# A change to a kernel

A Trainium2 kernel in Tile. Each change is traced through the code before it is run; then its result is given, and at the end why.

## The inputs

From the reference program:

~~~python
D_MODEL = 1024
BATCH = 1
SEQ = 2048
DEPTH = 1
HEAD_DIM = 64
HEADS_PER_GROUP = 8
DILATION_GROUPS = ((128, 1), (512, 4), (2048, 16))
N_GROUPS = len(DILATION_GROUPS)
ATTN_QKV_WIDTH = N_GROUPS * HEADS_PER_GROUP * HEAD_DIM
ATTN_OUT_WIDTH = HEADS_PER_GROUP * HEAD_DIM
BAND_BLOCK = 128
ROPE_THETA = 10000.0
LRU_WIDTH = 1024
LRU_BLOCKS = 16
LRU_BLOCK_WIDTH = LRU_WIDTH // LRU_BLOCKS
CONV_WIDTH = 4
LRU_C = 8.0
N_BRANCHES = 2
SPLIT_SIZES = (ATTN_QKV_WIDTH, ATTN_QKV_WIDTH, ATTN_QKV_WIDTH, ATTN_OUT_WIDTH,
               LRU_WIDTH, LRU_WIDTH, N_BRANCHES * D_MODEL)
IN_WIDTH = sum(SPLIT_SIZES)
SPLIT_POINTS = [int(v) for v in np.cumsum(SPLIT_SIZES)[:-1]]
DEEPNORM_ALPHA = (2.0 * DEPTH) ** 0.25
DEEPNORM_BETA = (8.0 * DEPTH) ** -0.25
LN_EPS = 1e-5
NEG_INF = -1e30
kernel_name = "hybrid_dilated_attn_rglru_deepnorm"
~~~

The reference program's inputs, by name, type and shape:

~~~text
x: float32 [1, 2048, 1024]
w_in: float32 [1, 1024, 9216]
b_in: float32 [1, 9216]
conv_w: float32 [1, 4, 1024]
conv_b: float32 [1, 1024]
lru_wr: float32 [1, 16, 64, 64]
lru_br: float32 [1, 1024]
lru_wi: float32 [1, 16, 64, 64]
lru_bi: float32 [1, 1024]
lru_lambda: float32 [1, 1024]
w_attn_proj: float32 [1, 512, 1024]
w_lru_proj: float32 [1, 1024, 1024]
w_out: float32 [1, 1024, 1024]
b_out: float32 [1, 1024]
ln_gain: float32 [1, 1024]
ln_bias: float32 [1, 1024]
~~~

## The kernel

This version passes the check below.

~~~python
from contextlib import ExitStack
import concourse.bass as bass
import concourse.tile as tile
from concourse import mybir
from concourse.masks import make_identity
from concourse._compat import with_exitstack
F32 = mybir.dt.float32
F32R = mybir.dt.float32r
AF = mybir.ActivationFunctionType
ALU = mybir.AluOpType
PSUM = bass.MemoryType.PSUM
DRAM = bass.MemoryType.DRAM
P = 128
S = 2048
D = 1024
KT = 8
NCH = 4
CH = 512
HP = 4
NEG = 1e30
ALPHA = 2.0 ** 0.25
EPS = 1e-5
FT_Q, FT_K, FT_V = 0, 12, 24
FT_GA, FT_U, FT_GL, FT_MA, FT_MB = 36, 40, 48, 56, 64
@with_exitstack
def hybrid_block_kernel(ctx: ExitStack, tc: tile.TileContext, a: dict, out: bass.AP):
    nc = tc.nc
    sp, act, dve, pool, pe = nc.sync, nc.scalar, nc.vector, nc.gpsimd, nc.tensor
    def flat(t):
        return t.bitcast(F32)
    dram = ctx.enter_context(tc.tile_pool(name="dram", bufs=1, space=DRAM))
    ga_scr = dram.tile([4 * P, S], F32, name="ga_scr")
    o_scr = [dram.tile([S, HP * 132], F32, name=f"o_scr{g}") for g in range(3)]
    at_scr = dram.tile([4 * P, S], F32, name="at_scr")
    hb_scr = dram.tile([D, S], F32, name="hb_scr")
    mg_scr = dram.tile([2 * D, S], F32, name="mg_scr")
    me_scr = dram.tile([D, S], F32, name="me_scr")
    cst = ctx.enter_context(tc.tile_pool(name="cst", bufs=1))
    ident = cst.tile([P, P], F32, name="ident")
    make_identity(nc, ident)
    mask = cst.tile([P, 256], F32, name="mask")
    pool.memset(mask, 0.0)
    pool.affine_select(out=mask[:, 0:P], in_=mask[:, 0:P], pattern=[[1, P]],
                       compare_op=ALU.is_ge, fill=NEG, base=0, channel_multiplier=-1)
    pool.affine_select(out=mask[:, P:256], in_=mask[:, P:256], pattern=[[-1, P]],
                       compare_op=ALU.is_ge, fill=NEG, base=0, channel_multiplier=1)
    b72 = cst.tile([P, 72], F32, name="b72")
    sp.dma_start(b72, a["b_in"])
    bh = cst.tile([P, 72], F32, name="bh")
    dve.tensor_scalar(out=bh, in0=b72, scalar1=0.5, scalar2=None, op0=ALU.mult)
    bq = cst.tile([P, 12], F32, name="bq")
    dve.tensor_scalar(out=bq, in0=b72[:, 0:12], scalar1=-0.125, scalar2=None, op0=ALU.mult)
    lr = cst.tile([P, 8, 8], F32, name="lr")
    sp.dma_start(lr, a["lru_vec"])
    brh = cst.tile([P, 2, 8], F32, name="brh")
    dve.tensor_scalar(out=brh, in0=lr[:, 5:7, :], scalar1=0.5, scalar2=None, op0=ALU.mult)
    sp2 = cst.tile([P, 8], F32, name="sp2")
    def softplus():
        lam = lr[:, 7, :]
        t = [cst.tile([P, 8], F32, name=f"spt{i}") for i in range(4)]
        dve.tensor_scalar(out=t[0], in0=lam, scalar1=-1.0, scalar2=None, op0=ALU.mult)
        dve.tensor_tensor(out=t[1], in0=lam, in1=t[0], op=ALU.min)
        act.activation(t[1], t[1], AF.Exp)
        dve.tensor_scalar(out=t[2], in0=t[1], scalar1=2.0, scalar2=None, op0=ALU.add)
        dve.reciprocal(out=t[2], in_=t[2])
        dve.tensor_tensor(out=t[1], in0=t[1], in1=t[2], op=ALU.mult)
        dve.tensor_tensor(out=t[2], in0=t[1], in1=t[1], op=ALU.mult)
        dve.tensor_scalar(out=t[3], in0=t[2], scalar1=1.0 / 17, scalar2=1.0 / 15, op0=ALU.mult, op1=ALU.add)
        for c in (13, 11, 9, 7, 5, 3, 1):
            dve.tensor_tensor(out=t[3], in0=t[3], in1=t[2], op=ALU.mult)
            dve.tensor_scalar(out=t[3], in0=t[3], scalar1=1.0 / c, scalar2=None, op0=ALU.add)
        dve.tensor_tensor(out=t[3], in0=t[3], in1=t[1], op=ALU.mult)
        dve.tensor_scalar(out=t[0], in0=t[0], scalar1=0.0, scalar2=2.0, op0=ALU.max, op1=ALU.mult)
        dve.scalar_tensor_tensor(out=sp2, in0=t[3], scalar=4.0, in1=t[0], op0=ALU.mult, op1=ALU.add)
    softplus()
    X = ctx.enter_context(tc.tile_pool(name="X", bufs=32))
    w_p = ctx.enter_context(tc.tile_pool(name="w_p", bufs=3))
    rs_p = ctx.enter_context(tc.tile_pool(name="rs_p", bufs=3))
    def big(shape, dt, name):
        return X.tile(shape, dt, name=name, tag="X")
    st12 = ctx.enter_context(ExitStack())
    at_p = st12.enter_context(tc.tile_pool(name="at_p", bufs=1))
    st_ps = ctx.enter_context(ExitStack())
    ps = st_ps.enter_context(tc.tile_pool(name="ps", bufs=2, space=PSUM))
    xh, xl = {}, {}
    def load_x(c, kp):
        h = big([P, 2, CH], F32R, f"xh{c}{kp}")
        l = big([P, 2, CH], F32R, f"xl{c}{kp}")
        j = 4 * c + kp
        r = at_p.tile([P, 2, CH], F32, tag=("q", "k", "cos", "sin")[j % 4], name=f"xr{c}{kp}")
        sp.dma_start(r, a["xT"][:, 2 * kp:2 * kp + 2, c * CH:(c + 1) * CH])
        for k in range(2):
            act.activation(h[:, k], r[:, k], AF.Copy)
            dve.tensor_tensor(out=l[:, k], in0=r[:, k], in1=flat(h[:, k]), op=ALU.subtract)
            xh[c, 2 * kp + k] = h[:, k]
            xl[c, 2 * kp + k] = l[:, k]
    W = {}
    def prep_w(f, half):
        r = w_p.tile([P, 4, P], F32, tag="wr", name=f"wr{f}_{half}")
        sp.dma_start(r, a["w_in"][f, :, 4 * half:4 * half + 4, :])
        h = w_p.tile([P, 4, P], F32R, tag="wh", name=f"wh{f}_{half}")
        l = w_p.tile([P, 4, P], F32R, tag="wl", name=f"wl{f}_{half}")
        act.activation(h, r, AF.Copy)
        pool.tensor_tensor(out=l, in0=r, in1=flat(h), op=ALU.subtract)
        W[f, half] = (h, l)
    order = []
    jobs = {"n": 0}
    late = []
    def defer(lag, fn):
        late.append((jobs["n"] + lag, fn))
    def run_late(final=False):
        while late and (final or late[0][0] <= jobs["n"]):
            late.pop(0)[1]()
    def job(f, c, evac, between=None):
        jobs["n"] += 1
        acc = ps.tile([P, CH], F32, tag="pj", name=f"pj{f}_{c}")
        n = 0
        for half in range(2):
            wh, wl = W[f, half]
            for k in range(4):
                kk = 4 * half + k
                for w, xx in ((wh, xh), (wh, xl), (wl, xh)):
                    pe.matmul(acc, w[:, k, :], xx[c, kk], start=(n == 0), stop=(n == 23))
                    n += 1
                    if n % 8 == 0:
                        if between:
                            between()
                        if n == 8:
                            run_late()
        evac(acc, f, c)
    def rs(name):
        return rs_p.tile([P, CH], F32, tag="rs", name=name)
    def evac_ga(acc, f, c):
        i = f - FT_GA
        t, g = rs(f"gat{i}{c}"), rs(f"gag{i}{c}")
        act.activation(t, acc, AF.Tanh, scale=0.5, bias=bh[:, f:f + 1])
        dve.tensor_scalar(out=g, in0=acc, scalar1=0.5, scalar2=bh[:, f:f + 1], op0=ALU.mult, op1=ALU.add)
        dve.scalar_tensor_tensor(out=g, in0=t, scalar=1.0, in1=g, op0=ALU.add, op1=ALU.mult)
        act.dma_start(ga_scr[i * P:(i + 1) * P, c * CH:(c + 1) * CH], g)
    def evac_mg(acc, f, c):
        i = f - FT_MA
        t = rs(f"mg{i}{c}")
        act.activation(t, acc, AF.Tanh, scale=0.5, bias=bh[:, f:f + 1])
        act.dma_start(mg_scr[i * P:(i + 1) * P, c * CH:(c + 1) * CH], t)
    prep_w(FT_GA, 0)
    load_x(0, 0)
    load_x(0, 1)
    prep_w(FT_GA, 1)
    for j in range(2, 4 * NCH):
        load_x(*divmod(j, 4))
    seq = [FT_GA + i for i in range(4)]
    for hp in range(HP):
        for g in range(3):
            seq += [FT_Q + 4 * g + hp, FT_K + 4 * g + hp, FT_V + 4 * g + hp]
        seq.append(FT_MA + hp)
    for i in range(8):
        seq += [FT_U + i, FT_GL + i]
        seq.append(FT_MA + 4 + i)
    seq += [FT_MB + 4 + i for i in range(4)]
    nxt = {f: (seq[i + 1] if i + 1 < len(seq) else None) for i, f in enumerate(seq)}
    def run_tile(f, evac, between=None):
        for c in range(NCH):
            if c == 2 and nxt[f] is not None:
                prep_w(nxt[f], 0)
            if c == 3 and nxt[f] is not None:
                prep_w(nxt[f], 1)
            job(f, c, evac, between)
    for i in range(4):
        run_tile(FT_GA + i, evac_ga)
    cos = at_p.tile([P, S], F32, tag="cos", name="cos")
    sin = at_p.tile([P, S], F32, tag="sin", name="sin")
    sp.dma_start(cos, a["cos"])
    sp.dma_start(sin, a["sin"])
    qT = at_p.tile([P, S], F32, tag="q", name="qT")
    kT = at_p.tile([P, S], F32, tag="k", name="kT")
    vv = at_p.tile([P, 16, 130], F32, tag="v", name="vv")
    dve.memset(vv[:, :, 0:1], 1.0)
    dve.memset(vv[:, :, 129:130], 1.0)
    cur = {"g": 0}
    tog = {"n": 0}
    def copy_ps(dst, src):
        tog["n"] += 1
        if tog["n"] % 2:
            act.activation(dst, src, AF.Copy)
        else:
            dve.tensor_copy(dst, src)
    def evac_qk(acc, f, c):
        g = cur["g"]
        isq = f < FT_K
        raw, sw = rs(f"raw{f}_{c}"), rs(f"sw{f}_{c}")
        if isq:
            act.activation(raw, acc, AF.Identity, scale=-0.125, bias=bq[:, f:f + 1])
        else:
            act.activation(raw, acc, AF.Identity, bias=b72[:, f:f + 1])
        for b in range(4):
            sp.dma_start(sw[32 * b:32 * b + 32], raw[32 * (b ^ 1):32 * (b ^ 1) + 32])
        cs = slice(c * CH, (c + 1) * CH)
        dve.tensor_tensor(out=raw, in0=raw, in1=cos[:, cs], op=ALU.mult)
        pool.tensor_tensor(out=sw, in0=sw, in1=sin[:, cs], op=ALU.mult)
        dst = (qT if isq else kT)[:, cs]
        dve.tensor_tensor(out=dst, in0=raw, in1=sw, op=ALU.add)
    def evac_v(acc, f, c):
        g = cur["g"]
        vt = rs(f"vt{f}_{c}")
        if g == 2:
            act.activation(vt.rearrange("p (r i) -> p i r", r=16), acc.rearrange("p (i r) -> p i r", r=16),
                           AF.Identity, bias=b72[:, f:f + 1])
        else:
            act.activation(vt, acc, AF.Identity, bias=b72[:, f:f + 1])
        tp = ps.tile([P, 4, P], F32, tag="t", name=f"vtp{f}_{c}", bufs=3)
        for b in range(4):
            if g == 1:
                src = vt.rearrange("p (j r) -> p r j", r=4)[:, b, :]
            else:
                src = vt[:, b * P:(b + 1) * P]
            pe.transpose(tp[:, b, :], src, ident)
        if g < 2:
            copy_ps(vv[:, 4 * c:4 * c + 4, 1:129], tp)
        else:
            for r4 in range(4):
                copy_ps(vv[32 * c:32 * c + 32].rearrange("p (q r) f -> p q r f", r=4)[:, :, r4, 1:129],
                        tp[32 * r4:32 * r4 + 32])
    def attention(hp, g):
        st = {}
        def lhs(t, h, n):
            hs = slice(h * 64, h * 64 + 64)
            if g == 0:
                return t[hs, n * P:(n + 1) * P]
            if g == 1:
                c, r = divmod(n, 4)
                return t[hs, c * CH:(c + 1) * CH].rearrange("p (j r) -> p r j", r=4)[:, r, :]
            return t[hs].rearrange("p (i r) -> p r i", r=16)[:, n, :]
        def prev(n):
            if g == 0:
                return n - 1 if n >= 1 else None
            if g == 1:
                return n - 4 if n >= 4 else None
            return None
        def step_s(n):
            pv = prev(n)
            lo = 0 if pv is not None else P
            s = [ps.tile([P, 256], F32, tag="s", name=f"s{hp}{g}_{n}_{h}", bufs=3) for h in range(2)]
            if n % 2 == 0:
                st["o"] = at_p.tile([P, 2, 132], F32, tag="osb", name=f"osb{hp}{g}_{n}", bufs=2)
            osb = st["o"]
            for h in range(2):
                q = lhs(qT, h, n)
                if pv is None:
                    k = lhs(kT, h, n)
                elif g == 0:
                    k = kT[h * 64:h * 64 + 64, (n - 1) * P:(n + 1) * P]
                else:
                    c, r = divmod(n, 4)
                    k = kT[h * 64:h * 64 + 64, (c - 1) * CH:(c + 1) * CH].rearrange("p (j r) -> p r j", r=4)[:, r, :]
                pe.matmul(s[h][:, lo:256], q, k, start=True, stop=True)
            p = at_p.tile([P, 2, 256], F32, tag="p", name=f"p{hp}{g}_{n}", bufs=3)
            for h in range(2):
                m = osb[:, n % 2, 130 + h:131 + h]
                dve.tensor_tensor_reduce(out=p[:, h, lo:256], in0=s[h][:, lo:256], in1=mask[:, lo:256],
                                         scale=1.0, scalar=3e38, op0=ALU.add, op1=ALU.min, accum_out=m)
                act.activation(p[:, h, lo:256], p[:, h, lo:256], AF.Exp, scale=-1.0, bias=m)
            st["p", n] = (p, lo, osb)
        def step_t(n):
            p, lo, osb = st["p", n]
            pt = ps.tile([P, 4, P], F32, tag="t", name=f"pt{hp}{g}_{n}", bufs=3)
            ptb = at_p.tile([P, 4, P], F32, tag="pt", name=f"ptb{hp}{g}_{n}", bufs=2)
            for h in range(2):
                for x in range(lo // P, 2):
                    pe.transpose(pt[:, 2 * h + x, :], p[:, h, x * P:(x + 1) * P], ident)
            if lo == 0:
                copy_ps(ptb, pt)
            else:
                copy_ps(ptb.rearrange("p (h x) f -> p h x f", x=2)[:, :, 1, :],
                        pt.rearrange("p (h x) f -> p h x f", x=2)[:, :, 1, :])
            st["t", n] = ptb
        def step_v(n):
            p, lo, osb = st.pop(("p", n))
            ptb = st.pop(("t", n))
            o = ps.tile([P, 130], F32, tag="t", name=f"o{hp}{g}_{n}", bufs=3)
            pv = prev(n)
            for h in range(2):
                for x in range(lo // P, 2):
                    kb = n if x else pv
                    pe.matmul(o[:, h * 65:h * 65 + 65], ptb[:, 2 * h + x, :], vv[:, kb, h * 65:h * 65 + 65],
                              start=(x == lo // P), stop=(x == 1))
            copy_ps(osb[:, n % 2, 0:130], o)
            if n % 2:
                dst = o_scr[g][:, hp * 132:(hp + 1) * 132]
                if g == 0:
                    dst = dst[(n - 1) * P:(n + 1) * P].rearrange("(b q) f -> q b f", b=2)
                elif g == 1:
                    c, r = divmod(n - 1, 4)
                    dst = dst[c * CH:(c + 1) * CH].rearrange("(q r) f -> q r f", r=4)[:, r:r + 2]
                else:
                    dst = dst.rearrange("(q r) f -> q r f", r=16)[:, n - 1:n + 1]
                sp.dma_start(dst, osb)
        for n in range(18):
            if n < 16:
                step_s(n)
            if 1 <= n <= 16:
                step_t(n - 1)
            if n >= 2:
                step_v(n - 2)
            yield
    pend = []
    def make_between():
        def between():
            if not pend:
                return
            it = pend[0]
            it[1] += 1
            want = it[2][min(it[1], len(it[2])) - 1]
            while it[3] < want:
                it[3] += 1
                try:
                    next(it[0])
                except StopIteration:
                    pend.pop(0)
                    return
        return between
    between = make_between()
    def drain():
        while pend:
            for _ in pend.pop(0)[0]:
                pass
    for hp in range(HP):
        for g in range(3):
            cur["g"] = g
            run_tile(FT_Q + 4 * g + hp, evac_qk, between)
            drain()
            run_tile(FT_K + 4 * g + hp, evac_qk, between)
            if g == 2:
                run_tile(FT_V + 4 * g + hp, evac_v, between)
                pend.append([attention(hp, g), 0, [min(19, 2 * (i + 1)) for i in range(12)], 0])
                run_tile(FT_MA + hp, evac_mg, between)
            else:
                f = FT_V + 4 * g + hp
                sched = []
                cum = [3, 6, 9, 11, 13, 15, 19]
                last = 0
                for v in cum:
                    for j in range(3):
                        sched.append(last + (v - last) * (j + 1) // 3)
                    last = v
                for c in range(NCH):
                    if c == 2:
                        prep_w(nxt[f], 0)
                    if c == 3:
                        prep_w(nxt[f], 1)
                    job(f, c, evac_v, between)
                    if c == 0:
                        pend.append([attention(hp, g), 0, sched, 0])
    drain()
    def lru_weights(f):
        r = rs_p.tile([P, 2, P], F32, tag="rs", name=f"gwr{f}")
        sp.dma_start(r[:, 0, :], a["wr"][f])
        sp.dma_start(r[:, 1, :], a["wi"][f])
        h = at_p.tile([P, 2, P], F32R, tag="osb", name=f"gwh{f}", bufs=2)
        l = at_p.tile([P, 2, P], F32R, tag="osb", name=f"gwl{f}", bufs=2)
        act.activation(h, r, AF.Copy)
        dve.tensor_tensor(out=l, in0=r, in1=flat(h), op=ALU.subtract)
        return [(h[:, j], l[:, j]) for j in range(2)]
    hst = {}
    def tmp(tag, name, bufs=1, dt=F32):
        return at_p.tile([P, CH], dt, tag=tag, name=name, bufs=bufs)
    def evac_u(acc, f, c):
        i = f - FT_U
        if c == 0:
            hst["ub"] = at_p.tile([P, S + 4], F32, tag="v", name=f"ub{i}")
            dve.memset(hst["ub"][:, 0:3], 0.0)
            hst["gw"] = lru_weights(i)
            hst["h"] = at_p.tile([P, S], F32, tag="q", name=f"h{i}")
        ub, h = hst["ub"], hst["h"]
        act.activation(ub[:, 3 + c * CH:3 + (c + 1) * CH], acc, AF.Identity, bias=b72[:, f:f + 1])
        nm = f"{i}_{c}"
        v = tmp("p", "v" + nm, 3)
        o = c * CH
        dve.tensor_scalar(out=v, in0=ub[:, o:o + CH], scalar1=lr[:, 0, i:i + 1], scalar2=lr[:, 4, i:i + 1],
                          op0=ALU.mult, op1=ALU.add)
        for j in range(1, 4):
            dve.scalar_tensor_tensor(out=v, in0=ub[:, o + j:o + j + CH], scalar=lr[:, j, i:i + 1], in1=v,
                                     op0=ALU.mult, op1=ALU.add)
        vhl = at_p.tile([P, 2, CH], F32R, tag="sin", name="vhl" + nm)
        vh, vl = vhl[:, 0], vhl[:, 1]
        act.activation(vh, v, AF.Copy)
        dve.tensor_tensor(out=vl, in0=v, in1=flat(vh), op=ALU.subtract)
        gw = hst["gw"]
        defer(1, lambda: lru_b(i, c, v, vh, vl, gw, h))
    def lru_b(i, c, v, vh, vl, gw, h):
        nm = f"{i}_{c}"
        o = c * CH
        t = []
        for j in range(2):
            g = ps.tile([P, CH], F32, tag="s", name=f"g{j}{nm}", bufs=3)
            wh, wl = gw[j]
            pe.matmul(g, wh, vh, start=True, stop=False)
            pe.matmul(g, wh, vl, start=False, stop=False)
            pe.matmul(g, wl, vh, start=False, stop=True)
            tt = tmp("pt", f"t{j}{nm}", 2)
            act.activation(tt, g, AF.Tanh, scale=0.5, bias=brh[:, j, i:i + 1])
            t.append(tt)
        tr, ti = t
        dve.scalar_tensor_tensor(out=ti, in0=ti, scalar=1.0, in1=v, op0=ALU.add, op1=ALU.mult)
        act.activation(tr, tr, AF.Tanh, scale=sp2[:, i:i + 1], bias=sp2[:, i:i + 1])
        q = v
        dve.tensor_scalar(out=q, in0=tr, scalar1=1.0, scalar2=None, op0=ALU.add)
        dve.reciprocal(out=q, in_=q)
        act.activation(tr, tr, AF.Sqrt)
        dve.tensor_tensor(out=tr, in0=tr, in1=q, op=ALU.mult)
        dve.tensor_tensor(out=tr, in0=tr, in1=ti, op=ALU.mult)
        dve.tensor_scalar(out=q, in0=q, scalar1=2.0, scalar2=-1.0, op0=ALU.mult, op1=ALU.add)
        dve.tensor_tensor_scan(out=h[:, o:o + CH], data0=q, data1=tr,
                               initial=(0.0 if c == 0 else h[:, o - 1:o]), op0=ALU.mult, op1=ALU.add)
    def evac_gl(acc, f, c):
        i = f - FT_GL
        h = hst["h"]
        o = c * CH
        t, g = rs(f"glt{i}{c}"), rs(f"glg{i}{c}")
        act.activation(t, acc, AF.Tanh, scale=0.5, bias=bh[:, f:f + 1])
        dve.tensor_scalar(out=g, in0=acc, scalar1=0.5, scalar2=bh[:, f:f + 1], op0=ALU.mult, op1=ALU.add)
        dve.scalar_tensor_tensor(out=g, in0=t, scalar=1.0, in1=g, op0=ALU.add, op1=ALU.mult)
        pool.tensor_tensor(out=g, in0=g, in1=h[:, o:o + CH], op=ALU.mult)
        pool.dma_start(hb_scr[i * P:(i + 1) * P, o:o + CH], g)
    def combine(tt):
        rows = slice(tt * P, (tt + 1) * P)
        oc = at_p.tile([P, 3, 4, 132], F32, tag="k", name=f"oc{tt}", bufs=1)
        for g in range(3):
            sp.dma_start(oc[:, g], o_scr[g][rows].rearrange("t (h f) -> t h f", h=4))
        ga = at_p.tile([P, 4, P], F32, tag="cos", name=f"ga{tt}")
        sp.dma_start(ga, ga_scr.rearrange("(h p) t -> p h t", p=P)[:, :, rows])
        mm = oc[:, :, :, 130:132]
        M = at_p.tile([P, 4, 2], F32, tag="cM", name=f"cM{tt}", bufs=1)
        E = at_p.tile([P, 3, 4, 2], F32, tag="cE", name=f"cE{tt}", bufs=1)
        L = at_p.tile([P, 3, 4, 2], F32, tag="cL", name=f"cL{tt}", bufs=1)
        dve.tensor_tensor(out=M, in0=mm[:, 0], in1=mm[:, 1], op=ALU.min)
        dve.tensor_tensor(out=M, in0=M, in1=mm[:, 2], op=ALU.min)
        for g in range(3):
            dve.tensor_tensor(out=E[:, g], in0=M, in1=mm[:, g], op=ALU.subtract)
        act.activation(E, E, AF.Exp)
        for g in range(3):
            dve.tensor_tensor(out=L[:, g, :, 0:1], in0=E[:, g, :, 0:1], in1=oc[:, g, :, 0:1], op=ALU.mult)
            dve.tensor_tensor(out=L[:, g, :, 1:2], in0=E[:, g, :, 1:2], in1=oc[:, g, :, 129:130], op=ALU.mult)
        dve.tensor_tensor(out=M, in0=L[:, 0], in1=L[:, 1], op=ALU.add)
        dve.tensor_tensor(out=M, in0=M, in1=L[:, 2], op=ALU.add)
        dve.reciprocal(out=M, in_=M)
        for g in range(3):
            dve.tensor_tensor(out=E[:, g], in0=E[:, g], in1=M, op=ALU.mult)
            ov = oc[:, g, :, 1:129].rearrange("p h (e d) -> p h e d", e=2)
            pool.tensor_tensor(out=ov, in0=ov, in1=E[:, g].unsqueeze(3).broadcast_to([P, 4, 2, 64]), op=ALU.mult)
        ov = [oc[:, g, :, 1:129] for g in range(3)]
        pool.tensor_tensor(out=ov[0], in0=ov[0], in1=ov[1], op=ALU.add)
        pool.tensor_tensor(out=ov[0], in0=ov[0], in1=ov[2], op=ALU.add)
        def fin():
            tp = ps.tile([P, 4, P], F32, tag="t", name=f"ctp{tt}", bufs=3)
            for h in range(4):
                pe.transpose(tp[:, h, :], oc[:, 0, h, 1:129], ident)
            dve.tensor_tensor(out=ga, in0=ga, in1=tp, op=ALU.mult)
            sp.dma_start(at_scr.rearrange("(h p) t -> p h t", p=P)[:, :, rows], ga)
        defer(3, fin)
    for i in range(8):
        run_tile(FT_U + i, evac_u)
        combine(2 * i)
        run_tile(FT_GL + i, evac_gl)
        combine(2 * i + 1)
        run_tile(FT_MA + 4 + i, evac_mg)
    run_late(True)
    st12.close()
    X2 = ctx.enter_context(tc.tile_pool(name="X2", bufs=12))
    def big2(shape, dt, name):
        return X2.tile(shape, dt, name=name, tag="X2")
    HH = {}
    def load_h(c, k):
        j = 12 * c + k
        t = (big2 if j % 20 < 12 else big)([P, 2, CH], F32R, f"h{c}_{k}")
        r = w_p.tile([P, CH], F32, tag="wr", name=f"hraw{c}_{k}")
        src = at_scr[k * P:(k + 1) * P] if k < 4 else hb_scr[(k - 4) * P:(k - 3) * P]
        sp.dma_start(r, src[:, c * CH:(c + 1) * CH])
        act.activation(t[:, 0], r, AF.Copy)
        dve.tensor_tensor(out=t[:, 1], in0=r, in1=flat(t[:, 0]), op=ALU.subtract)
        HH[c, k] = t
    FW = {}
    def prep_fw(f):
        wa = big([P, 2, 4, P], F32R, f"wa{f}")
        wl = [big([P, 2, 4, P], F32R, f"wl{f}{j}") for j in range(2)]
        for j, w in enumerate([wa] + wl):
            r = rs(f"fwr{f}{j}").rearrange("p (k f) -> p k f", f=P)
            sp.dma_start(r, a["w_f1"][f, :, 4 * j:4 * j + 4, :])
            act.activation(w[:, 0], r, AF.Copy, scale=0.5)
            dve.scalar_tensor_tensor(out=w[:, 1], in0=r, scalar=0.5, in1=flat(w[:, 0]), op0=ALU.mult, op1=ALU.subtract)
            for k in range(4):
                FW[f, 4 * j + k] = (w[:, 0, k, :], w[:, 1, k, :])
    WO = {}
    def prep_wo(k):
        h, l = big([P, D], F32R, f"woh{k}"), big([P, D], F32R, f"wol{k}")
        for j in range(2):
            cs = slice(j * CH, (j + 1) * CH)
            r = rs(f"wor{k}{j}")
            sp.dma_start(r, a["w_out"][k * P:(k + 1) * P, cs])
            act.activation(h[:, cs], r, AF.Copy)
            dve.tensor_tensor(out=l[:, cs], in0=r, in1=flat(h[:, cs]), op=ALU.subtract)
        WO[k] = (h, l)
    for i in range(4):
        run_tile(FT_MB + 4 + i, evac_mg)
        if i < 3:
            for k in range(4 * i, 4 * i + 4):
                load_h(0, k)
    st_ps.close()
    fp = ctx.enter_context(tc.tile_pool(name="fp", bufs=2, space=PSUM))
    for f in range(8):
        prep_fw(f)
    for c in range(NCH):
        cs = slice(c * CH, (c + 1) * CH)
        for f in range(8):
            ga = w_p.tile([P, CH], F32, tag="wh", name=f"gA{c}{f}")
            gb = w_p.tile([P, CH], F32, tag="wl", name=f"gB{c}{f}")
            sp.dma_start(ga, mg_scr[f * P:(f + 1) * P, cs])
            sp.dma_start(gb, mg_scr[D + f * P:D + (f + 1) * P, cs])
            ya = fp.tile([P, CH], F32, tag="ya", name=f"ya{c}{f}")
            yb = fp.tile([P, CH], F32, tag="yb", name=f"yb{c}{f}")
            for k in range(12):
                y = ya if k < 4 else yb
                wh, wl = FW[f, k]
                xx = HH[c, k]
                pe.matmul(y, wh, xx[:, 0], start=(k in (0, 4)), stop=False)
                pe.matmul(y, wh, xx[:, 1], start=False, stop=False)
                pe.matmul(y, wl, xx[:, 0], start=False, stop=(k in (3, 11)))
            dve.scalar_tensor_tensor(out=ga, in0=ga, scalar=1.0, in1=ya, op0=ALU.add, op1=ALU.mult)
            dve.scalar_tensor_tensor(out=gb, in0=gb, scalar=1.0, in1=yb, op0=ALU.add, op1=ALU.mult)
            pool.tensor_tensor(out=ga, in0=ga, in1=gb, op=ALU.add)
            pool.dma_start(me_scr[f * P:(f + 1) * P, cs], ga)
            if c + 1 < NCH:
                for k in range(12 * f // 8, 12 * (f + 1) // 8):
                    load_h(c + 1, k)
            else:
                prep_wo(f)
    vec = []
    for j in range(3):
        t = big2([P, D], F32, f"vec{j}")
        sp.dma_start(t, a["vecs"][j:j + 1, :].broadcast_to([P, D]))
        vec.append(t)
    epst = cst.tile([P, 1], F32, name="epst")
    dve.memset(epst, EPS)
    for tt in range(16):
        rows = slice(tt * P, (tt + 1) * P)
        m = big2([P, 8, P], F32, f"m{tt}")
        sp.dma_start(m, me_scr.rearrange("(k p) t -> p k t", p=P)[:, :, rows])
        mh = big2([P, 8, P], F32R, f"mh{tt}")
        ml = big2([P, 8, P], F32R, f"ml{tt}")
        act.activation(mh, m, AF.Copy)
        pool.tensor_tensor(out=ml, in0=m, in1=flat(mh), op=ALU.subtract)
        x = big([P, D], F32, f"x{tt}")
        sp.dma_start(x, a["x"][rows, :])
        dve.scalar_tensor_tensor(out=x, in0=x, scalar=ALPHA, in1=vec[0], op0=ALU.mult, op1=ALU.add)
        st = cst.tile([P, 2, 6], F32, tag="st", name=f"st{tt}", bufs=2)
        for hf in range(2):
            hs = slice(hf * CH, (hf + 1) * CH)
            z = fp.tile([P, CH], F32, tag="z", name=f"z{tt}{hf}", bufs=4)
            for k in range(8):
                wh, wl = WO[k][0][:, hs], WO[k][1][:, hs]
                pe.matmul(z, mh[:, k], wh, start=(k == 0), stop=False)
                pe.matmul(z, mh[:, k], wl, start=False, stop=False)
                pe.matmul(z, ml[:, k], wh, start=False, stop=(k == 7))
            dve.tensor_tensor(out=x[:, hs], in0=x[:, hs], in1=z, op=ALU.add)
            dve.bn_stats(out=st[:, hf, :], in_=x[:, hs])
        mv = cst.tile([P, 4], F32, tag="mv", name=f"mv{tt}", bufs=2)
        dve.bn_aggr(out=mv[:, 0:2], in_=st)
        act.activation(mv[:, 2:3], mv[:, 1:2], AF.Sqrt, bias=epst)
        dve.reciprocal(out=mv[:, 2:3], in_=mv[:, 2:3])
        dve.tensor_scalar(out=mv[:, 1:2], in0=mv[:, 1:2], scalar1=EPS, scalar2=-0.5, op0=ALU.add, op1=ALU.mult)
        dve.tensor_tensor(out=mv[:, 3:4], in0=mv[:, 2:3], in1=mv[:, 2:3], op=ALU.mult)
        dve.tensor_scalar(out=mv[:, 3:4], in0=mv[:, 3:4], scalar1=mv[:, 1:2], scalar2=1.5, op0=ALU.mult, op1=ALU.add)
        dve.tensor_tensor(out=mv[:, 2:3], in0=mv[:, 2:3], in1=mv[:, 3:4], op=ALU.mult)
        for hf in range(2):
            hs = slice(hf * CH, (hf + 1) * CH)
            dve.scalar_tensor_tensor(out=x[:, hs], in0=x[:, hs], scalar=mv[:, 0:1], in1=vec[1][:, hs],
                                     op0=ALU.subtract, op1=ALU.mult)
            dve.scalar_tensor_tensor(out=x[:, hs], in0=x[:, hs], scalar=mv[:, 2:3], in1=vec[2][:, hs],
                                     op0=ALU.mult, op1=ALU.add)
            act.dma_start(out[rows, hs], x[:, hs])
def _layout(inp):
    import numpy as np
    i = {k: np.asarray(v) for k, v in inp.items()}
    half = 32
    inv = np.float32(10000.0) ** (-np.arange(half, dtype=np.float32) / np.float32(half))
    ang = (np.arange(S, dtype=np.float32)[None, :] * inv[:, None]).astype(np.float32)
    co = np.cos(ang.astype(np.float64)).astype(np.float32)
    si = np.sin(ang.astype(np.float64)).astype(np.float32)
    def ft(v):
        return v.reshape(8, P).T
    def blockdiag(w):
        z = np.zeros((8, P, P), w.dtype)
        for g in range(16):
            f, e = divmod(g, 2)
            z[f, 64 * e:64 * e + 64, 64 * e:64 * e + 64] = w[g]
        return z
    d = {
        "x": i["x"].reshape(S, D),
        "xT": i["x"].reshape(S, KT, P).transpose(2, 1, 0),
        "w_in": i["w_in"].reshape(KT, P, 72, P).transpose(2, 1, 0, 3),
        "b_in": i["b_in"].reshape(72, P).T,
        "lru_vec": np.stack([ft(i["conv_w"][0, j]) for j in range(4)]
                            + [ft(i["conv_b"][0]), ft(i["lru_br"][0]), ft(i["lru_bi"][0]), ft(i["lru_lambda"][0])], axis=1),
        "wr": blockdiag(i["lru_wr"][0]),
        "wi": blockdiag(i["lru_wi"][0]),
        "w_f1": np.concatenate([i["w_attn_proj"][0].reshape(4, P, 8, P), i["w_lru_proj"][0].reshape(8, P, 8, P)]
                               ).transpose(2, 1, 0, 3),
        "w_out": i["w_out"][0],
        "vecs": np.stack([i["b_out"][0], i["ln_gain"][0], i["ln_bias"][0]]),
        "cos": np.concatenate([co, co, co, co]),
        "sin": np.concatenate([-si, si, -si, si]),
    }
    return {k: np.ascontiguousarray(v) for k, v in d.items()}
def kernel(**inputs):
    import concourse.bacc as _bacc
    import concourse.tile as _tile
    from concourse import mybir as _mybir
    from concourse.bass_utils import run_bass_kernel_spmd as _run
    nc = _bacc.Bacc("TRN2", target_bir_lowering=False, num_devices=1)
    lay = _layout(inputs)
    arrays, aps = {}, {}
    for name, v in lay.items():
        arrays[f"in_{name}_dram"] = v
        aps[name] = nc.dram_tensor(f"in_{name}_dram", v.shape, _mybir.dt.from_np(v.dtype), kind="ExternalInput").ap()
    out = nc.dram_tensor("out_0_dram", (S, D), _mybir.dt.float32, kind="ExternalOutput").ap()
    with _tile.TileContext(nc) as tc:
        hybrid_block_kernel(tc, aps, out)
    r = _run(nc, [arrays], core_ids=[0])
    return r.results[0]["out_0_dram"].reshape(1, S, D)
~~~

## The check

Each version is built for the chip and then run in the instruction-level simulator with its race detector on. The run must end, and the outputs must be finite and agree with the reference within bounds. A version can fail by a data race, a semaphore race, a deadlock, NaN or inf, wrong values, a read of memory that it has not written, or a refusal by the build. The simulator fills memory that was never written with NaN and refuses most reads of bytes that still belong to an earlier tile. Tile gives a tile its slot at its first write; tiles of one tag take their slots in the order in which the code first writes them, while other ready work may be reordered; a deadlock over slots is found when the kernel is built.

## Change 1, to the kernel above

~~~diff
--- before.py
+++ after.py
@@ -73,6 +73,8 @@
         dve.tensor_scalar(out=t[0], in0=t[0], scalar1=0.0, scalar2=2.0, op0=ALU.max, op1=ALU.mult)
         dve.scalar_tensor_tensor(out=sp2, in0=t[3], scalar=4.0, in1=t[0], op0=ALU.mult, op1=ALU.add)
     softplus()
+    sp4n = cst.tile([P, 8], F32, name="sp4n")
+    dve.tensor_scalar(out=sp4n, in0=sp2, scalar1=-2.0, scalar2=None, op0=ALU.mult)
     X = ctx.enter_context(tc.tile_pool(name="X", bufs=32))
     w_p = ctx.enter_context(tc.tile_pool(name="w_p", bufs=3))
     rs_p = ctx.enter_context(tc.tile_pool(name="rs_p", bufs=3))
@@ -109,8 +111,9 @@
     def defer(lag, fn):
         late.append((jobs["n"] + lag, fn))
     def run_late(final=False):
-        while late and (final or late[0][0] <= jobs["n"]):
-            late.pop(0)[1]()
+        for e in [e for e in late if final or e[0] <= jobs["n"]]:
+            late.remove(e)
+            e[1]()
     def job(f, c, evac, between=None):
         jobs["n"] += 1
         acc = ps.tile([P, CH], F32, tag="pj", name=f"pj{f}_{c}")
@@ -128,8 +131,6 @@
                         if n == 8:
                             run_late()
         evac(acc, f, c)
-    def rs(name):
-        return rs_p.tile([P, CH], F32, tag="rs", name=name)
     def evac_ga(acc, f, c):
         i = f - FT_GA
         t, g = rs(f"gat{i}{c}"), rs(f"gag{i}{c}")
@@ -158,8 +159,24 @@
         seq.append(FT_MA + 4 + i)
     seq += [FT_MB + 4 + i for i in range(4)]
     nxt = {f: (seq[i + 1] if i + 1 < len(seq) else None) for i, f in enumerate(seq)}
+    def rs(name):
+        return rs_p.tile([P, CH], F32, tag="rs", name=name)
+    FW = {}
+    def prep_fw(f):
+        wa = big([P, 2, 4, P], F32R, f"wa{f}")
+        wl = [big([P, 2, 4, P], F32R, f"wl{f}{j}") for j in range(2)]
+        for j, w in enumerate([wa] + wl):
+            r = rs(f"fwr{f}{j}").rearrange("p (k f) -> p k f", f=P)
+            sp.dma_start(r, a["w_f1"][f, :, 4 * j:4 * j + 4, :])
+            act.activation(w[:, 0], r, AF.Copy, scale=0.5)
+            dve.scalar_tensor_tensor(out=w[:, 1], in0=r, scalar=0.5, in1=flat(w[:, 0]), op0=ALU.mult, op1=ALU.subtract)
+            for k in range(4):
+                FW[f, 4 * j + k] = (w[:, 0, k, :], w[:, 1, k, :])
     def run_tile(f, evac, between=None):
         for c in range(NCH):
+            if c == 1 and nxt[f] is None:
+                for j in range(2):
+                    prep_fw(j)
             if c == 2 and nxt[f] is not None:
                 prep_w(nxt[f], 0)
             if c == 3 and nxt[f] is not None:
@@ -338,6 +355,8 @@
                 sched = []
                 cum = [3, 6, 9, 11, 13, 15, 19]
                 last = 0
+                if g == 0:
+                    sched += [0, 0]
                 for v in cum:
                     for j in range(3):
                         sched.append(last + (v - last) * (j + 1) // 3)
@@ -385,8 +404,9 @@
         act.activation(vh, v, AF.Copy)
         dve.tensor_tensor(out=vl, in0=v, in1=flat(vh), op=ALU.subtract)
         gw = hst["gw"]
-        defer(1, lambda: lru_b(i, c, v, vh, vl, gw, h))
-    def lru_b(i, c, v, vh, vl, gw, h):
+        defer(1, lambda: lru_b(i, c, v, vhl, gw, h))
+    def lru_b(i, c, v, vhl, gw, h):
+        vh, vl = vhl[:, 0], vhl[:, 1]
         nm = f"{i}_{c}"
         o = c * CH
         t = []
@@ -401,14 +421,17 @@
             t.append(tt)
         tr, ti = t
         dve.scalar_tensor_tensor(out=ti, in0=ti, scalar=1.0, in1=v, op0=ALU.add, op1=ALU.mult)
+        q = v
+        act.activation(q, tr, AF.Exp, scale=sp4n[:, i:i + 1], bias=sp4n[:, i:i + 1])
         act.activation(tr, tr, AF.Tanh, scale=sp2[:, i:i + 1], bias=sp2[:, i:i + 1])
-        q = v
-        dve.tensor_scalar(out=q, in0=tr, scalar1=1.0, scalar2=None, op0=ALU.add)
-        dve.reciprocal(out=q, in_=q)
+        w = at_p.tile([P, CH], F32, tag="cos", name="w" + nm)
+        dve.tensor_scalar(out=q, in0=q, scalar1=0.5, scalar2=0.5, op0=ALU.mult, op1=ALU.add)
+        dve.scalar_tensor_tensor(out=w, in0=tr, scalar=1.0, in1=q, op0=ALU.add, op1=ALU.mult)
+        dve.scalar_tensor_tensor(out=q, in0=w, scalar=2.0, in1=q, op0=ALU.subtract, op1=ALU.mult)
         act.activation(tr, tr, AF.Sqrt)
-        dve.tensor_tensor(out=tr, in0=tr, in1=q, op=ALU.mult)
-        dve.tensor_tensor(out=tr, in0=tr, in1=ti, op=ALU.mult)
-        dve.tensor_scalar(out=q, in0=q, scalar1=2.0, scalar2=-1.0, op0=ALU.mult, op1=ALU.add)
+        dve.tensor_tensor(out=ti, in0=ti, in1=q, op=ALU.mult)
+        dve.scalar_tensor_tensor(out=tr, in0=ti, scalar=-1.0, in1=tr, op0=ALU.mult, op1=ALU.mult)
+        dve.tensor_scalar(out=q, in0=q, scalar1=-2.0, scalar2=-1.0, op0=ALU.mult, op1=ALU.add)
         dve.tensor_tensor_scan(out=h[:, o:o + CH], data0=q, data1=tr,
                                initial=(0.0 if c == 0 else h[:, o - 1:o]), op0=ALU.mult, op1=ALU.add)
     def evac_gl(acc, f, c):
@@ -419,14 +442,14 @@
         act.activation(t, acc, AF.Tanh, scale=0.5, bias=bh[:, f:f + 1])
         dve.tensor_scalar(out=g, in0=acc, scalar1=0.5, scalar2=bh[:, f:f + 1], op0=ALU.mult, op1=ALU.add)
         dve.scalar_tensor_tensor(out=g, in0=t, scalar=1.0, in1=g, op0=ALU.add, op1=ALU.mult)
-        pool.tensor_tensor(out=g, in0=g, in1=h[:, o:o + CH], op=ALU.mult)
+        dve.tensor_tensor(out=g, in0=g, in1=h[:, o:o + CH], op=ALU.mult)
         pool.dma_start(hb_scr[i * P:(i + 1) * P, o:o + CH], g)
     def combine(tt):
         rows = slice(tt * P, (tt + 1) * P)
         oc = at_p.tile([P, 3, 4, 132], F32, tag="k", name=f"oc{tt}", bufs=1)
         for g in range(3):
             sp.dma_start(oc[:, g], o_scr[g][rows].rearrange("t (h f) -> t h f", h=4))
-        ga = at_p.tile([P, 4, P], F32, tag="cos", name=f"ga{tt}")
+        ga = at_p.tile([P, 4, P], F32, tag="ga", name=f"ga{tt}")
         sp.dma_start(ga, ga_scr.rearrange("(h p) t -> p h t", p=P)[:, :, rows])
         mm = oc[:, :, :, 130:132]
         M = at_p.tile([P, 4, 2], F32, tag="cM", name=f"cM{tt}", bufs=1)
@@ -456,12 +479,12 @@
                 pe.transpose(tp[:, h, :], oc[:, 0, h, 1:129], ident)
             dve.tensor_tensor(out=ga, in0=ga, in1=tp, op=ALU.mult)
             sp.dma_start(at_scr.rearrange("(h p) t -> p h t", p=P)[:, :, rows], ga)
-        defer(3, fin)
+        defer(4, fin)
     for i in range(8):
+        defer(3, lambda: combine(2 * i))
+        defer(9, lambda: combine(2 * i + 1))
         run_tile(FT_U + i, evac_u)
-        combine(2 * i)
         run_tile(FT_GL + i, evac_gl)
-        combine(2 * i + 1)
         run_tile(FT_MA + 4 + i, evac_mg)
     run_late(True)
     st12.close()
@@ -478,17 +501,6 @@
         act.activation(t[:, 0], r, AF.Copy)
         dve.tensor_tensor(out=t[:, 1], in0=r, in1=flat(t[:, 0]), op=ALU.subtract)
         HH[c, k] = t
-    FW = {}
-    def prep_fw(f):
-        wa = big([P, 2, 4, P], F32R, f"wa{f}")
-        wl = [big([P, 2, 4, P], F32R, f"wl{f}{j}") for j in range(2)]
-        for j, w in enumerate([wa] + wl):
-            r = rs(f"fwr{f}{j}").rearrange("p (k f) -> p k f", f=P)
-            sp.dma_start(r, a["w_f1"][f, :, 4 * j:4 * j + 4, :])
-            act.activation(w[:, 0], r, AF.Copy, scale=0.5)
-            dve.scalar_tensor_tensor(out=w[:, 1], in0=r, scalar=0.5, in1=flat(w[:, 0]), op0=ALU.mult, op1=ALU.subtract)
-            for k in range(4):
-                FW[f, 4 * j + k] = (w[:, 0, k, :], w[:, 1, k, :])
     WO = {}
     def prep_wo(k):
         h, l = big([P, D], F32R, f"woh{k}"), big([P, D], F32R, f"wol{k}")
@@ -506,7 +518,7 @@
                 load_h(0, k)
     st_ps.close()
     fp = ctx.enter_context(tc.tile_pool(name="fp", bufs=2, space=PSUM))
-    for f in range(8):
+    for f in range(2, 8):
         prep_fw(f)
     for c in range(NCH):
         cs = slice(c * CH, (c + 1) * CH)
~~~

### Trace

1. The hunks in order:
- `sp4n`: new `cst` tile [128,8] F32, written from `sp2`.
- `run_late`: takes a snapshot of due entries instead of popping the head.
- `rs` moved below `nxt`. `FW`/`prep_fw` moved above `run_tile`. `run_tile` calls `prep_fw(0)` and `prep_fw(1)` at c == 1 when `nxt[f] is None` (tags X and rs).
- `sched` gets `[0, 0]` in front for g == 0.
- `lru_b` takes `vhl`. New Exp, new tile `w` on tag "cos", new algebra for `q`, `tr` and `ti`.
- `evac_gl`: the last product moves from Pool to Vector.
- `combine`: `ga` moves from tag "cos" to a new tag "ga". `fin` is deferred by 4.
- Both `combine` calls are deferred, by 3 and 9. The later `prep_fw` loop starts at 2.

2. `sp4n`. Its writer reads `sp2` after `softplus()` has written it. Value -2·sp2, eight columns. Its later reads are `sp4n[:, i:i + 1]`, i in 0..7. Written before read.

3. `run_late` and the late-bound `i`. Could `lambda: combine(2 * i)` see a later `i`? Let n0 be the job count when iteration i begins; the iteration has 12 jobs. The first lambda is due at n0+3, during job 3 (u, c=2). The second is due at n0+9, during job 9 (mg, c=0). Both run while `i` still holds its value. `late.remove(e)` runs in a loop over a snapshot, so a `fin` appended inside `combine` is kept for later. The tuples differ by function, so the right one is removed.

4. Tag "k" with bufs=1 holds `oc`. combine(2i) is in job 3 and its `fin` in job 7. combine(2i+1) is in job 9 and its `fin` in job 13, the next iteration's job 1. The next `oc` is in job 15. Each `oc` is read for the last time before the next is written. For i=7, fin(15) goes out in `run_late(True)`, before `st12.close()` and before `load_h` reads `at_scr`. No slot cycle.

5. The moved closures. `evac_ga` names `rs` before its definition in the text, but it first runs inside `run_tile(FT_GA, ...)`, after `def rs`. `prep_fw` uses `big`, `rs` and `flat`, all bound by then.

6. X slots for the early `prep_fw`. All 32 slots hold 16 xh and 16 xl. `nxt` is None only for f=71. At c == 1, job c=0 of that tile has made the last reads of chunk 0: 4 xh and 4 xl, so 8 slots come free. Two `prep_fw` calls take 6. `load_h(0, k)` has j = 0..11 and uses `big2`, not X. The wait is on matmuls already issued, and the jobs c=1..3 read other tiles. No cycle.

7. The `sched` prefix. Could a q chunk be overwritten before `step_s` reads it? The unprefixed values are 1,2,3,4,5,6,7,8,9,9,10,11,11,12,13,13,14,15,16,17,19. V jobs 1..3 make 9 calls.
- Next Q job 0 ends at call 12: value 9, so n ≤ 8 issued. Chunk 0 holds n 0..3, all read.
- Job 1 ends at call 15: value 11, n ≤ 10; chunk 1 needs n ≤ 7.
- Job 2 ends at call 18: value 13, n ≤ 12; chunk 2 needs n ≤ 11.
- Job 3 ends at call 21: value 16, n ≤ 15, exactly what chunk 3 needs.

`drain()` finishes the rest before K and V are rewritten. Closed with no step to spare.

8. The algebra. With t = tanh(sp2(r+1)), the old `q` is 1/(1+t) = (1+e)/2, where e = exp(-2·sp2(r+1)). The new code forms q0 = 0.5e+0.5, w = (1+t)q0, then q = (w-2)q0, the negative of one Newton step. `ti` times `q` is negative, and -1·ti·sqrt(t) is positive again. -2q-1 gives the old 2q-1. `v` is read by the `ti` line before Exp overwrites it through `q`. The sign and scale agree.

9. `w` and `vhl`. `cos` is last read in the attention phase's `evac_qk`; `w` is written whole before its read. `vhl` of chunk c is read in job c+1, and the next `vhl` is written only after that job. `h` chunk 3 is scanned in job 5, while the gl product for chunk 3 comes after job 8. Vector operands lie in SBUF; the moved product is legal there.

10. Space, since the new "ga" tag gives at_p one more buffer. Bytes per partition, small tiles rounded up to 32:
- X: 32·4096 = 131072.
- w_p: 3 tags·3·2048 = 18432.
- rs_p: 3·2048 = 6144.
- cst before: 512+1024+288+288+64+256+64+32+128, then epst 32, st 128, mv 64, total 2880.
- at_p before: q, k, cos, sin at 8192 each = 32768; v 16·130·4 = 8320; osb 2·1056 = 2112; p 3·2048 = 6144; pt 2·2048 = 4096; cM, cE, cL 32+96+96 = 224. Total 53664.

Sum before: 131072+18432+6144+2880+53664 = 212192. The Trainium skill (SBUF) gives 224 KiB active less 16 KiB descriptor scratch, about 208 KiB, or about 212,800 bytes. The passing kernel fits with about 600 bytes left.

11. After: "ga" adds 4·128·4 = 2048 and `sp4n` adds 32, giving 214272, or about 1,400 above about 212,800. Does anything shrink? "cos" still needs 8192 for the `cos` tile, and "ga" is a separate tag in the same pool, open over the same span. Leaving out the late cst tiles (224 bytes) gives 214048, still over. X2 comes after `st12.close()` and cannot help. All five pools are open together.

12. Weighing. Slots, order, closures and algebra close. The excess does not depend on schedule and would be met at allocation, before any run. The remaining doubt is the exact usable size, which the skill gives as approximate. The forecast is that the build finds no room for at_p.

Verdict before the run: the build refuses it (chance of passing: 19 in 100).

### Result

The version was refused by the build.

~~~text
ValueError: Not enough space for pool "at_p" with 54.40625 kb per partition, max_allocated=0 in MemoryType.SB. There was 53 kb per partition left
  Pool allocated at kernel.py:84
  line 638, in kernel: hybrid_block_kernel(tc, aps, out)
~~~

## Trying a fix

Steps 10 and 11 found it: the new "ga" tag lifts at_p from 53664 to 55712 bytes, the message's 54.40625 kb, against 53 kb left. Returning `ga` to "cos" needs another home for `w`; tag "p" already has three 2048-byte slots.

~~~diff
--- before.py
+++ after.py
@@ -425,5 +425,5 @@
         act.activation(q, tr, AF.Exp, scale=sp4n[:, i:i + 1], bias=sp4n[:, i:i + 1])
         act.activation(tr, tr, AF.Tanh, scale=sp2[:, i:i + 1], bias=sp2[:, i:i + 1])
-        w = at_p.tile([P, CH], F32, tag="cos", name="w" + nm)
+        w = tmp("p", "w" + nm, 3)
         dve.tensor_scalar(out=q, in0=q, scalar1=0.5, scalar2=0.5, op0=ALU.mult, op1=ALU.add)
         dve.scalar_tensor_tensor(out=w, in0=tr, scalar=1.0, in1=q, op0=ALU.add, op1=ALU.mult)
@@ -450,5 +450,5 @@
         for g in range(3):
             sp.dma_start(oc[:, g], o_scr[g][rows].rearrange("t (h f) -> t h f", h=4))
-        ga = at_p.tile([P, 4, P], F32, tag="ga", name=f"ga{tt}")
+        ga = at_p.tile([P, 4, P], F32, tag="cos", name=f"ga{tt}")
         sp.dma_start(ga, ga_scr.rearrange("(h p) t -> p h t", p=P)[:, :, rows])
         mm = oc[:, :, :, 130:132]
~~~

at_p returns to 53664 bytes, 52.40625 kb, under the 53 kb left. On "p", only `v` and `w` of one chunk need to live together; both end in `lru_b`, before the next `v`, so three slots suffice. Each `ga` ends at its `fin`, four jobs after its `combine` and before the next one. The risk left is a fault that the refused build hid, in the early `prep_fw` or the deferred calls. Chance of passing: 88 in 100.

The patched version passed the check.

The run confirms that the pools now fit and that the parts of change 1 which the patch keeps pass the check; the first placement of `ga` and `w` was never run, and the patched version was not run on a chip. The patch cures the shortage. It gives up the separate "ga" slot and lets `w` take slots that `v` could use; `rs_p` might be another place for `w`. Neither line was tested alone. "Each `ga` ends at its `fin`, four jobs after its `combine`" is false for `ga15`: `run_late(True)` issues that `fin` after three.

## Why change 1 failed

Rule, from the message: a pool must fit in the space the earlier pools leave per partition. The deciding line is `ga = at_p.tile([P, 4, P], F32, tag="ga", ...)`.

Before the change `ga` shared tag "cos", whose slot is sized by the `cos` tile at 8192 bytes, so it cost nothing extra. Without `sp4n` the new tag alone would already exceed the limit, by about 1,400 bytes.

On a chip. The build refuses this version, so no program exists and nothing reaches a chip.

The trace in hindsight. The forecast was right, and steps 10 and 11 decided it. On the doubt in step 12 about the usable size, the skill's approximate 208 KiB agrees with the message to within its rounding: 212992 less 158560 for the other pools is 54432 bytes, about 53.2 kb. By this count 214272 bytes were refused and the patched version's 212224 were accepted. Recounting the job numbers of steps 3 and 4, the schedule values of step 7 and the algebra of step 8 gives the same figures. One number in step 9 is off by one: with jobs counted from 1, as in steps 3 and 4, `vhl` of chunk c is written after job c+1 and read in job c+2, not c+1. The next `vhl` is still written only after that job, so the conclusion holds. The patched version keeps those parts and passed with them, the late-bound `i` of step 3 included.

To carry over. When a tile is given its own tag in a nearly full pool, add its whole size times its buffers, and subtract only what the old tag's slots shrink by, which is nothing while that tag's largest tile stays; here the old slot stayed at 8192 bytes and only about 600 bytes were free.
